# A change to a kernel

A Trainium2 kernel in raw Bass. Each change is traced through the code before it is run; then its result is given, and at the end why.

## The inputs

From the reference program:

~~~python
D_MODEL = 1024
BATCH = 1
SEQ = 256
DEPTH = 2
CTX_LEN = 256
GRID_W = 64
N_MOD = 9
D_FF = 2816
NORM_EPS = 1e-6
RWKV_HEAD = 64
D_RWKV = 3 * D_MODEL // 4
RWKV_HEADS = D_RWKV // RWKV_HEAD
DECAY_RANK = 64
ICLR_RANK = 64
GATE_RANK = 128
DECAY_SCALE = 0.606531
GN_EPS = 64e-5
D_FOURIER = D_MODEL // 4
FOURIER_GROUPS = 4
FOURIER_GROUP = D_FOURIER // FOURIER_GROUPS
D_A_IN = 3 * D_RWKV + DECAY_RANK + ICLR_RANK + GATE_RANK
D_EVEN_IN = D_A_IN + D_FOURIER
D_MIX_EVEN = D_RWKV + D_FOURIER
D_CONV = 3 * D_MODEL // 4
CONV_WIDTH = 31
POOL_WIDTHS = (2, 4, 8, 16)
D_POOL = D_MODEL // 4
POOL_GROUP = D_POOL // len(POOL_WIDTHS)
D_ODD_IN = 2 * D_CONV + D_POOL
D_MIX_ODD = D_CONV + D_POOL
DN_ALPHA = (2.0 * DEPTH) ** 0.25
DN_BETA = (8.0 * DEPTH) ** -0.25
LN_EPS = 1e-5
RG_WIDTH = D_MODEL
RG_BLOCKS = 16
RG_BLOCK = RG_WIDTH // RG_BLOCKS
CONV_W = 4
RG_C = 8.0
GLA_HEADS = 4
GLA_DK = (D_MODEL // 2) // GLA_HEADS
GLA_DV = D_MODEL // GLA_HEADS
GLA_RANK = 16
MLA_V = 128
def setup_inputs(seed=0):
    out = dict(first_inputs(seed))
    for name, value in second_inputs(seed + 1).items():
        if name != "x":
            out[name + "_2"] = value
    return out
def setup_inputs(seed=0):
    import zlib
    import numpy as np
    out = dict(_drawn_inputs(seed))
    spreads = {}
    factors = {'ctx': 3.627,
     'c_ctx': 5.616,
     'e_k_k': 6.907,
     'e_gn_w': 6.038,
     'e_gn_b': 8.0,
     'o_conv_b': 8.0,
     'o_cnorm_g': 4.989,
     'o_pool_scale': 3.985,
     'mod_b_2': 4.684,
     'conv_b_2': 8.0,
     'rg_ba_2': 31.733,
     'rg_bx_2': 8.0,
     'gla_wa2_2': 3.402,
     'gla_ba_2': 8.0,
     'gla_norm_g_2': 8.0,
     'q_norm_g_2': 8.0,
     'kv_norm_g_2': 8.0}
    for name, (base, spread) in spreads.items():
        noise = np.random.default_rng([zlib.crc32(name.encode()), seed]).standard_normal(out[name].shape)
        drawn = base * np.exp(spread * noise) if base else spread * noise
        out[name] = __import__('jax').numpy.asarray(drawn.astype(out[name].dtype))
    for name, factor in factors.items():
        out[name] = (out[name] * factor).astype(out[name].dtype)
    return out
~~~

## The kernel

This version passes the check below. Parts that the changes do not touch are left out, as marked.

~~~python
from contextlib import ExitStack
import numpy as np
import concourse.bass as bass
from concourse import mybir
ALU = mybir.AluOpType
ACT = mybir.ActivationFunctionType
AX = mybir.AxisListType
F32 = mybir.dt.float32
I32 = mybir.dt.int32
P = 128
D = 1024
DT = D // P
S = 256
# ... lines 14 to 18 left out
PRE = 4
PRE_COLS = 512
PRE_TILES = PRE * PRE_COLS // P
GROUP = 4
SLOT = FT * 2 * P
HD = 64
RT = 6
# ... lines 26 to 43 left out
def constant_table():
    parts, at, n = [], {}, 0
    def add(name, a):
        nonlocal n
        full = np.zeros((P, a.shape[1]), np.float32)
        full[:a.shape[0]] = a
        parts.append(full)
        at[name] = (n, a.shape[1])
        n += a.shape[1]
    add("ident", np.eye(P))
    add("ones", np.ones((P, P)))
# ... lines 55 to 61 stand in the diff
    for w in (2, 4, 8, 16):
        m = np.zeros((S, S))
# ... lines 64 to 69 left out
    up = [i[:, None] < i[None, :], i[:, None] > i[None, :]]
    eye = np.eye(HD, dtype=bool)
# ... lines 72 to 78 left out
    reset = np.ones((P, S))
# ... lines 80 to 86 left out
    f = (np.float32(10000.0) ** (-np.arange(h, dtype=np.float32) / np.float32(h))).astype(np.float32)
    add("freq", np.concatenate([f, f])[:, None])
# ... lines 89 to 98 stand in the diff
    def __init__(self, names):
        self.names = names
        self.first = [0]
        for of in names:
# ... lines 103 to 107 left out
        self.eng, self.sem, self.n = eng, sem, 0
# ... lines 109 to 115 left out
def build(nc, t, out, table_at, stop=None):
    stop = STOP if stop is None else stop
    with ExitStack() as ctx:
        def sb(name, shape, dt=F32):
            return ctx.enter_context(nc.sbuf_tensor(name, shape, dt))
        def sem(name):
            return ctx.enter_context(nc.semaphore(name))
# ... lines 123 to 125 left out
        X = sb("X", [P, 2, DT, S])
        Y = sb("Y", [P, DT, 2 * S])
        ARENA = sb("ARENA", [P, AR])
        W = [sb(f"W{i}", [P, SLOT]) for i in range(2)]
        ADAW = sb("ADAW", [P, 2, GROUP, D])
        CB = sb("CB", [P, 2, D])
        JUNK = sb("JUNK", [P, D])
        SIL = sb("SIL", [P, 2, 2 * S])
# ... lines 134 to 138 left out
        PSF = ctx.enter_context(nc.psum_tensor("PS", [P, 8 * 512], F32))
        PS = [PSF[:, 512 * i:512 * (i + 1)] for i in range(8)]
# ... lines 141 to 150 left out
        PIECES = 4
        def tab(name):
            a, n = table_at[name]
            return CT[:, a:a + n]
        def vec(name, i, n=1):
            a = VEC_AT[name] + i
            return VEC[:, a:a + n]
        ident, ones = tab("ident"), tab("ones")
        eps = {e: tab("eps")[:, k:k + 1] for k, e in enumerate(("rms", "gn", "ln", "rms2", "one", "zero", "halfpi"))}
# ... lines 160 to 167 left out
        s_acc = sem("modulation_group_done")
        s_junk = sem("products_thrown_away")
        s_w = [sem(f"weights_loaded{i}") for i in range(2)]
        s_mm = sem("dense_tile_done")
        s_ev = sem("dense_tile_read")
# ... lines 173 to 179 left out
        s_dve = sem("vector_chain")
        s_act = sem("scalar_chain")
        plan = []
        count = {"w": 0, "t": PRE, "silu": 0}
# ... lines 184 to 188 left out
            sec["ends"] = [sec["t0"] + tiles * (j + 1) for j in range(PAIRS)]
# ... lines 190 to 196 left out
        def proj(chunks):
            sec = dict(kind="proj", chunks=chunks, w0=count["w"], t0=count["t"])
            sec["ends"], n = [], sec["t0"]
            for _, tiles in chunks:
                n += len(tiles)
                sec["ends"].append(n)
            sec["t1"] = n
            count["w"] += len(chunks)
            count["t"] = n
            plan.append(sec)
            return sec
# ... lines 208 to 216 left out
        def wide(c, kt, cols=2 * P):
            return wslot(c)[:, 0:kt * cols].rearrange("p (k n) -> p k n", k=kt)
        HP = 2 * HD
        R_ = region(0, [RT, S])
        V_ = region(1536, [RT, S])
        K_ = region(3072, [RT, S])
        WA = region(4608, [S])
        GD = region(4864, [S])
        U_ = region(5120, [2, S])
        KD = [region(5632 + 1536 * d, [RT, S]) for d in range(2)]
        KA = [region(8704 + 1536 * d, [RT, S]) for d in range(2)]
        Q_ = [region(11776 + 1560 * d, [RT, 4, HD + 1]) for d in range(2)]
        ZP = region(14896, [2, S + 2])
# ... lines 230 to 251 stand in the diff
            return t_[:, UNIT * k:UNIT * (k + n)]
# ... lines 253 to 266 left out
        def half(g):
# ... lines 268 to 295 left out
        s_mix = sem("mixer_weights_loaded")
# ... lines 297 to 304 stand in the diff
        s_pf = [sem(f"first_product_done{t}") for t in range(NT)]
        s_vd = [sem(f"scan_vector_read{t}") for t in range(NT)]
        s_vf = [sem(f"first_product_masked{t}") for t in range(NT)]
        s_va = [sem(f"scan_scalar_read{t}") for t in range(NT)]
# ... lines 309 to 315 stand in the diff
                eng.wait_ge(s_pp[t], e_pe.after(n, e_pe.names[n][-1]))
# ... lines 317 to 352 stand in the diff
                c = sec["w0"] + j
                pe.wait_ge(s_w[c % 2], 32 * (c // 2 + 1))
                kt, n_ = src.shape[1], src.shape[2]
                for q in tiles:
                    pe.wait_ge(s_ev, idx - 3)
                    x = rhs(idx - sec["t0"])
                    m_ = min(P, n_ - q * P)
                    for k in range(kt):
                        last = mm(PS[idx % 4][0:m_, 0:S], wide(c, kt, n_)[:, k, q * P:q * P + m_], x(k),
                                  start=(k == 0), stop=(k == kt - 1))
                    last.then_inc(s_mm, 1)
                    idx += 1
        def rwkv_scan_pe(pe, mm, seq):
            lat = seq == 1
# ... lines 367 to 419 left out
            for n in range(n0, n0 + CH):
# ... lines 421 to 481 left out
                for t in range(NT):
# ... lines 483 to 485 left out
                    products(t, 1, True, (KHT, VT1), (BHT, UU1)).then_inc(s_pp[t], 1)
# ... lines 487 to 550 stand in the diff
                    c = n % CH if d == 0 else CH - 1 - n % CH
                    ex, inc = (0, 1) if d == 0 else (1, 0)
                    end = inc + (HD - 1 if d == 0 else 0)
# ... lines 554 to 574 left out
            for n in range(n0, n0 + CH):
# ... lines 576 to 594 left out
                for t in range(NT):
                    act.wait_ge(s_pp[t], e_pe.after(n, "KBT"))
                    A(part(KHT, t), flat(t, 1, 0), ACT.Copy)
                    A(part(BHT, t), flat(t, 1, 1), ACT.Copy, scale=-1.0).then_inc(s_va[t], 1)
# ... lines 599 to 617 left out
                    out(UU1, t, 0).then_inc(s_va[t], 1)
# ... lines 619 to 677 stand in the diff
                return tab(name).rearrange("p (d e) -> p d e", d=2).unsqueeze(1).to_broadcast([P, TQ, 2, HD])
# ... lines 679 to 685 left out
            def first_b(t, n):
                dve.wait_ge(s_pf[t], e_first.after(n, "B0"))
                of = flat(t, 1).rearrange("p (q d e) -> p q d e", q=TQ, d=2)
                V.tensor_tensor(cols4(MD)[:, qs(t)], of, mask("mblk"), ALU.mult).then_inc(s_vf[t], 1)
# ... lines 690 to 695 left out
            n0 = CH * seq
# ... lines 697 to 700 left out
            for n in range(n0, n0 + CH):
# ... lines 702 to 731 left out
                    out(Q1, t, 0).then_inc(s_vd[t], 1)
# ... lines 733 to 738 stand in the diff
                for t in range(NT):
# ... lines 740 to 747 left out
                for t in range(NT):
                    dve.wait_ge(s_pp[t], e_pe.after(n, "ST"))
                    if lat:
                        dve.wait_ge(s_pp[t], e_pe.after(n, "Y"))
# ... lines 752 to 757 left out
                    if lat:
                        for f in range(2):
                            c = n % CH if f == 0 else CH - 1 - n % CH
# ... lines 761 to 766 stand in the diff
            def chunk(n, d):
                c = n % CH if d == 0 else CH - 1 - n % CH
                return slice(c * HD, (c + 1) * HD)
# ... lines 770 to 816 left out
        def rwkv_dve(dve, V, link, ph):
            m = mixers["rwkv"]
            DS = 0.606531
            link(V.tensor_scalar(MU[:, 0], vec("e_mu", 0, 20), -1.0, 1.0, ALU.mult, ALU.add))
            link(V.tensor_scalar(MU[:, 1], vec("e_mu", 0, 20), 0.5, None, ALU.mult))
            link(V.tensor_scalar(OKA[:, :], vec("e_k_a", 0, RT), -1.0, 1.0, ALU.mult, ALU.add))
# ... lines 823 to 825 left out
            V.memset(Q_[0], 0.0).then_inc(s_shift, 1)
            dve.wait_ge(s_shift, 1)
# ... lines 828 to 922 stand in the diff
                idx = sec["t0"] + i
# ... lines 924 to 926 left out
            dve.wait_ge(s_ev, sec["t1"])
# ... lines 928 to 943 left out
        def conv_plan():
            w = t["o_w_in"][0].rearrange("(k p) n -> p k n", p=P)
            def cols(a):
                return w[:, :, a:a + 2 * P]
# ... lines 948 to 955 left out
            def first(sp):
                sp.wait_ge(s_ev, m["pin"]["t0"])
                for g in range(4):
                    sp.dma_start(POOLW[(g % 2) * HD:(g % 2 + 1) * HD, g // 2], t["o_pool_w"][0, g]).then_inc(s_cw, 16)
# ... lines 960 to 1113 left out
            def cols(a, n_=2 * P):
                return w[:, :, a:a + n_]
# ... lines 1116 to 1338 left out
                    ins = V.tensor_tensor_scan(BC[:, h], tab("reset"), LA[:, h], 0.0, ALU.mult, ALU.add)
# ... lines 1340 to 1637 left out
        mixers = {}
        few = [1, 0, 1, 1, 0, 1, 0, 1, 1, 0, 1] + [1] * 4
        F = [ffn(f1[0], d1[0], 2 * S, [2, 1, 1, 2, 1, 1, 2, 1, 1, 1, 1] + [3, 2, 2, 2], 0, 2, 0.5)]
# ... lines 1641 to 1651 left out
        ends = [e for sec in plan for e in sec["ends"]]
        group0 = 0
        for sec in F:
# ... lines 1655 to 1659 left out
        def add(kind, *args):
            phases.append((kind, *args))
# ... lines 1662 to 1664 left out
        def sum_squares(T, scale, e, centred=False):
# ... lines 1666 to 1735 left out
        def _(sp):
# ... lines 1737 to 1743 left out
            def load_gu(sec, j, u):
                c = sec["w0"] + u
                for g in range(2):
                    sp.dma_start(gate_up(c)[:, g], sec["gu"][:, :, bass.ds(j * (2 * P) + g * FF, 2 * P)])\
                      .then_inc(s_w[c % 2], 16)
            def load_down(sec, j, u):
                c = sec["w0"] + PAIRS + u
                for g in range(2):
                    ks = slice(g * PAIRS, (g + 1) * PAIRS)
                    sp.dma_start(wide(c, FT)[:, ks], sec["down"][:, ks, bass.ds(j * (2 * P), 2 * P)])\
                      .then_inc(s_w[c % 2], 16)
            for sec in plan:
                if sec["w0"] > last_chunk:
                    continue
                if sec["kind"] == "ffn":
# ... lines 1759 to 1762 left out
                    with steps(sp, 2, PAIRS - 1, 2) as j:
                        for u in range(2):
                            sp.wait_ge(s_mm, j * per + (base + per * (u - 1)))
# ... lines 1766 to 1771 left out
                else:
                    if "first" in sec:
                        sec["first"](sp)
                    for j, (src, tiles) in enumerate(sec["chunks"]):
# ... lines 1776 to 1778 left out
                        ns = slice(0, n)
                        halves = [(slice(0, kt // 2), ns), (slice(kt // 2, kt), ns)] if kt > 1 else \
# ... lines 1781 to 1786 stand in the diff
                ks = slice(DT // PIECES * i, DT // PIECES * (i + 1))
                sp.wait_ge(s_xr, n_final - PIECES + 1 + i)
                sp.dma_start(out[:, ks.start * S:ks.stop * S], X[:, 0, ks].rearrange("p k n -> p (k n)")).then_inc(s_out, 16)
            sp.wait_ge(s_out, 16 * PIECES)
        @block.gpsimd
        def _(pool):
            for g, (layer, tile) in enumerate(ADA_GROUPS):
# ... lines 1794 to 1805 stand in the diff
                    pool.wait_ge(s_acc, g - 1)
# ... lines 1807 to 1809 left out
        def _(pe):
# ... lines 1811 to 1823 left out
            def ffn(sec, n_y):
                T, w0, t0, per = sec["T"], sec["w0"], sec["t0"], sec["per"]
                def unit(u, dyn):
                    c = w0 + u
                    n_w = 32 * (c // 2 + 1)
                    pe.wait_ge(s_w[c % 2], n_w if dyn is None else dyn * 16 + n_w)
# ... lines 1830 to 1957 left out
        def _(dve):
# ... lines 1959 to 2087 left out
            def center(n_ns, n_x):
# ... lines 2089 to 2091 left out
                for i in range(PIECES):
                    x = X[:, 0, kt * i:kt * (i + 1)]
                    V.tensor_tensor(x, x, RS[:, 0:S].unsqueeze(1).to_broadcast([P, kt, S]),
                                    ALU.subtract).then_inc(s_xr, 1)
# ... lines 2096 to 2120 left out
            for ph in phases:
                kind, args = ph[0], ph[1:]
# ... lines 2123 to 2127 left out
                elif kind == "mix":
                    mixers[args[0]]["dve"](dve, V, link, ph)
                elif kind in ("gates", "rms", "scaled", "modulate", "center", "layer_norm"):
# ... lines 2131 to 2137 stand in the diff
    import concourse.bacc as bacc
    from concourse.bass_utils import run_bass_kernel_spmd
    nc = bacc.Bacc("TRN2", target_bir_lowering=False, num_devices=1)
    table, table_at = constant_table()
    arrays, t = {}, {}
    laid = {name: inputs[name] for name in INPUTS}
# ... lines 2144 to 2149 stand in the diff
    laid["xT"] = both.transpose(3, 0, 2, 1).reshape(P, 2 * DT * S)
    w = [np.asarray(a) for a in (*inputs["ada_w"], *inputs["mod_w_2"])]
# ... lines 2152 to 2164 left out
~~~

## The check

Each version is built for the chip and then run in the instruction-level simulator with its race detector on. The run must end, and the outputs must be finite and agree with the reference within bounds. A version can fail by a data race, a semaphore race, a deadlock, NaN or inf, wrong values, a read of memory that it has not written, or a refusal by the build. The simulator fills memory that was never written with NaN and refuses most reads of bytes that still belong to an earlier tile.

## Change 1, to the kernel above

~~~diff
--- before.py
+++ after.py
@@ -55,7 +55,7 @@
     half = np.kron(np.eye(2), np.ones((HD, HD)))
     add("half", half)
     a = 2 * np.pi * np.outer(np.arange(HD), np.arange(HD)) / HD
-    add("four_c", np.concatenate([np.kron(np.eye(2), np.cos(a)), np.kron(np.eye(2), np.sin(a))], 1) / np.sqrt(S * HD))
+    four_c = np.concatenate([np.kron(np.eye(2), np.cos(a)), np.kron(np.eye(2), np.sin(a))], 1) / np.sqrt(S * HD)
     b = 2 * np.pi * (np.outer(np.arange(S), np.arange(S)) % S) / S
     four_n = np.concatenate([np.cos(b)[:P], np.cos(b)[P:], -np.sin(b)[:P], -np.sin(b)[P:]], 1)
     pool = []
@@ -89,10 +89,13 @@
     q = np.arange(P)
     add("causal", np.concatenate([(np.arange(S)[None] > q[:, None]) * -3.0e38,
                                   (np.arange(S)[None] > q[:, None] + P) * -3.0e38], 1))
-    add("gla_mask", (i[:, None] <= i[None, :]).astype(float))
+    head = (np.arange(RT * P) // HD)[:, None] == np.arange(2 * RT)[None, :]
+    add("heads", head.reshape(RT, P, 2 * RT).transpose(1, 0, 2).reshape(P, RT * 2 * RT))
+    add("spread", head.T)
     add("eps", np.tile(np.array([[1e-6, 64e-5, 1e-5 / ALPHA ** 2, 1e-5, 1.0, 0.0, np.pi / 2]]), (P, 1)))
     at["resident"] = (0, n)
     add("four_n", four_n)
+    add("four_c", four_c)
     add("pool", np.concatenate(pool, 1))
     return np.concatenate(parts, 1).astype(np.float32), at
 class Events:
@@ -230,22 +233,22 @@
         P65 = region(15412, [4, HD + 1])
         SG = SIL[:, 0, :].rearrange("p (a b) -> p a b", a=2)
         TS = SIL[:, 1, 0:S]
-        T1 = W[0][:, 0:1536].rearrange("p (m t) -> p m t", m=RT)
-        T2 = W[1][:, 0:1536].rearrange("p (m t) -> p m t", m=RT)
-        WUP = W[0][:, 1536:3072].rearrange("p (d n) -> p d n", d=2)
+        CN = SIL[0:2 * RT, 1, S:2 * S]
         YF = Y[:, :, :].rearrange("p a b -> p (a b)")
-        GUP, FN = YF[:, 0:768], YF[:, 768:1792]
-        PT1 = YF[:, 1792:3328].rearrange("p (m t) -> p m t", m=RT)
-        PT2 = KA[0]
+        GUP, FN, FC = YF[:, 0:768], YF[:, 768:1792], YF[:, 1792:2048]
+        PT1 = YF[:, 2048:3584].rearrange("p (m t) -> p m t", m=RT)
+        PT2, BON = KA[0], KD[0]
         F1 = KA[1].rearrange("p m t -> p (m t)")[:, 0:1024].rearrange("p (a b c) -> p a b c", a=2, b=2)
         ZO = region(11776, [DT, S])
-        YO = X[:, 1, 0:RT]
+        YO, FO = X[:, 1, 0:RT], X[:, 1, RT:DT]
         MU = sb("MU", [P, 2, 20])
         OKA = sb("OKA", [P, RT])
         WC = sb("WC", [P, 2, RT, 2])
         NT, TQ, CH = 2, RT // 2, 4
         UNIT = RT * 2 * HD
         AWF = ADAW[:, :, :, :].rearrange("p a b c -> p (a b c)")
+        T1 = AWF[:, 0:RT * S].rearrange("p (m t) -> p m t", m=RT)
+        WUP_REST = AWF[:, 2 * GROUP * D - 512:2 * GROUP * D]
         CBF = CB[:, :, :].rearrange("p a b -> p (a b)")
         def unit(i, n=1):
             t_, k = (W[0], i) if i < 7 else (W[1], i - 7) if i < 14 else (AWF, i - 14) if i < 24 else (CBF, i - 24)
@@ -297,8 +300,12 @@
         s_shift = sem("tile_shifted")
         s_tanh = sem("tanh_ready")
         s_scan = sem("decay_scanned")
-        s_kk = sem("keys_scaled")
         s_sq2 = sem("key_squares_ready")
+        s_ka = sem("rates_scaled")
+        s_kd = sem("direction_keys_ready")
+        s_kp = sem("key_norm_product_done")
+        s_nr = sem("key_norms_ready")
+        s_cn = sem("head_norms_inverted")
         s_feat = sem("features_ready")
         s_init = sem("scan_buffers_cleared")
         s_pp = [sem(f"scan_product_done{t}") for t in range(NT)]
@@ -309,7 +316,10 @@
         s_ex = [sem(f"exps_ready{t}") for t in range(NT)]
         s_po = [sem(f"scan_pool_done{t}") for t in range(NT)]
         s_post = sem("bonus_terms_ready")
+        s_pm = sem("post_product_done")
+        s_pd = sem("post_product_read")
         s_pa = sem("post_activations_ready")
+        s_zo = sem("mixed_heads_ready")
         def scan_over(eng, seq):
             n = CH * (seq + 1) - 1
             for t in range(NT):
@@ -317,36 +327,60 @@
                 eng.wait_ge(s_vd[t], e_dve.after(n, e_dve.names[n][-1]))
                 eng.wait_ge(s_va[t], e_act.after(n, "UU1"))
                 eng.wait_ge(s_po[t], e_pool.after(n, "ET2I"))
+        FRONT = [([18, 6, 7], [8, 9, 10, 11, 12, 13], [14, 15, 16, 17]),
+                 ([18, 19, 6, 7], [8, 9, 10, 11, 0, 1], [2, 3, 4, 5, 12, 13, 14, 15, 16, 17, 20, 21])]
+        SPREAD_AFTER = [1, 0]
+        def front_at(seq, t0):
+            first, middle, last = FRONT[seq]
+            at, n = {}, t0
+            for f in first:
+                at[f] = n
+                n += 1
+            for i, f in enumerate(middle):
+                at[f], at["up", 2 * i], at["up", 2 * i + 1] = n, n + 1, n + 3
+                n += 5
+            for f in last:
+                at[f] = n
+                n += 1
+            return at, n
         def rwkv_plan():
             w = t["e_w_in"][0].rearrange("(k p) n -> p k n", p=P)
-            def cols(a, n=2 * P):
-                return w[:, :, a:a + n]
-            m = dict(pa=proj([(cols(256 * j), [0, 1]) for j in range(3, 9)] + [(cols(2304, P), [0])]))
-            m["fa"] = count["t"]
-            count["t"] += 27
-            m["pb"] = proj([(cols(256 * j), [0, 1]) for j in range(11)])
-            m["fb"] = count["t"]
-            count["t"] += 27
-            m["post"] = count["t"]
-            count["t"] += 3 * 4 + 2 + 1
+            def front(seq):
+                at, end = front_at(seq, count["t"])
+                first, middle, last = FRONT[seq]
+                tiles = first + middle + last
+                chunks, ends = [], []
+                while tiles:
+                    n_ = 1 if seq == 0 and tiles[0] == 18 else 2
+                    a = tiles[0] * P
+                    chunks.append((w[:, :, a:a + n_ * P], list(range(n_))))
+                    ends.append(at[tiles[n_ - 1]] + 1)
+                    tiles = tiles[n_:]
+                sec = dict(kind="proj", chunks=chunks, w0=count["w"], t0=count["t"], t1=end, ends=ends, at=at)
+                count["w"] += len(chunks)
+                count["t"] = end
+                plan.append(sec)
+                return sec
+            m = dict(pa=front(0))
+            m["pb"] = front(1)
             wo = t["e_w_out"][0].rearrange("(k p) n -> p k n", p=P)
             m["pc"] = proj([(wo[:, :, 256 * j:256 * (j + 1)], [0, 1]) for j in range(4)])
             m["t1"] = count["t"]
-            m["pa"]["then"] = lambda sp: rwkv_ups(sp, m["pa"]["t1"])
+            def ups(sp):
+                sp.wait_ge(s_acc, F[1]["group0"])
+                sp.dma_start(JUNK[:, :], t["e_ups"][:, 0:D]).then_inc(s_mix, 16)
+                sp.dma_start(WUP_REST, t["e_ups"][:, D:2 * RT * P]).then_inc(s_mix, 16)
+            m["pa"]["after"] = {1: ups}
             m["pb"]["first"] = lambda sp: scan_over(sp, 0)
             m["pc"]["first"] = lambda sp: scan_over(sp, 1)
             def then(sp):
-                rwkv_ups(sp, m["pb"]["t1"])
+                sp.wait_ge(s_mm, m["pb"]["t1"])
                 sp.dma_start(GUP, t["e_g_up"][0]).then_inc(s_mix, 16)
                 a, n_ = table_at["four_n"]
-                sp.dma_start(FN, t["table"][:, a:a + n_]).then_inc(s_mix, 16)
+                sp.dma_start(YF[:, 768:2048], t["table"][:, a:a + n_ + table_at["four_c"][1]]).then_inc(s_mix, 16)
             m["pb"]["then"] = then
             m.update(pe=rwkv_pe, act=rwkv_act, dve=rwkv_dve)
             return m
-        def rwkv_ups(sp, t1):
-            sp.wait_ge(s_mm, t1)
-            sp.dma_start(WUP[0:HD], t["e_w_up"][0].rearrange("d r n -> r d n")).then_inc(s_mix, 16)
-            sp.dma_start(WUP[HD:P], t["e_a_up"][0].rearrange("d r n -> r d n")).then_inc(s_mix, 16)
         def proj_pe(pe, mm, sec, rhs):
             idx = sec["t0"]
             for j, (src, tiles) in enumerate(sec["chunks"]):
@@ -487,64 +521,99 @@
                     if lat:
                         pe.wait_ge(s_vd[t], e_dve.after(n, "UU0"))
                         products(t, 0, False, (MST, keys(n, 1)), (VT0, ARK), (UU0, ARB[n % 2])).then_inc(s_pp[t], 1)
+        def spread(mm, banks, done):
+            for g, b in enumerate(banks):
+                for q in range(2):
+                    last = mm(PS[b][:, q * S:(q + 1) * S], tab("spread")[0:2 * RT, (2 * g + q) * P:(2 * g + q + 1) * P], CN,
+                              start=True, stop=True)
+                last.then_inc(done, 1)
         def rwkv_pe(pe, mm, ph):
             m = mixers["rwkv"]
             pe.wait_ge(s_y, ph[2])
             for seq in range(2):
                 sec = m["pa" if seq == 0 else "pb"]
+                at = sec["at"]
+                first, middle, last = FRONT[seq]
+                order = first + middle + last
                 off = S if seq == 0 else 0
-                proj_pe(pe, mm, sec, lambda i: lambda k: Y[:, k, off:off + S])
-                idx = m["fa" if seq == 0 else "fb"]
-                pe.wait_ge(s_tanh, seq + 1)
-                pe.wait_ge(s_mix, 32 if seq == 0 else 96)
-                for d in range(2):
-                    for q in range(RT):
-                        for h in (slice(0, HD), slice(HD, P)):
-                            pe.wait_ge(s_ev, idx - 3)
-                            mm(PS[idx % 4][:, 0:S], WUP[h, d, q * P:(q + 1) * P], WA[h], start=True, stop=True)\
-                                .then_inc(s_mm, 1)
-                            idx += 1
+                def tile(f):
+                    n_ = order.index(f)
+                    j, q = ((n_ + 1) // 2, (n_ + 1) % 2) if seq == 0 and n_ else divmod(n_, 2)
+                    if seq == 0:
+                        j, q = (0, 0) if n_ == 0 else (1 + (n_ - 1) // 2, (n_ - 1) % 2)
+                    c = sec["w0"] + j
+                    pe.wait_ge(s_w[c % 2], 32 * (c // 2 + 1))
+                    pe.wait_ge(s_ev, at[f] - 3)
+                    cols = sec["chunks"][j][0].shape[2]
+                    for k in range(DT):
+                        last_ = mm(PS[at[f] % 4][:, 0:S], wide(c, DT, cols)[:, k, q * P:(q + 1) * P], Y[:, k, off:off + S],
+                                   start=(k == 0), stop=(k == DT - 1))
+                    last_.then_inc(s_mm, 1)
+                def up(i):
+                    w = JUNK[:, i * P:(i + 1) * P] if i < 8 else WUP_REST[:, (i - 8) * P:(i - 7) * P]
+                    for j, h in enumerate((slice(0, HD), slice(HD, P))):
+                        idx = at["up", i] + j
+                        pe.wait_ge(s_ev, idx - 3)
+                        mm(PS[idx % 4][:, 0:S], w[h], WA[h], start=True, stop=True).then_inc(s_mm, 1)
+                for f in first:
+                    tile(f)
+                for i, f in enumerate(middle):
+                    tile(f)
+                    if i == 0:
+                        pe.wait_ge(s_tanh, 1 if seq == 0 else 2)
+                        pe.wait_ge(s_mix, 32)
+                    up(2 * i)
+                    up(2 * i + 1)
                 pe.wait_ge(s_sq2, seq + 1)
-                for g in range(3):
-                    pe.wait_ge(s_ev, idx - 3)
-                    mm(PS[idx % 4][:, :], tab("half"), T1[:, 2 * g:2 * g + 2, :], start=True, stop=True).then_inc(s_mm, 1)
-                    idx += 1
-                pe.wait_ge(s_ev, idx)
+                for q in range(RT):
+                    last_ = mm(PS[4][0:2 * RT, 0:S], tab("heads")[:, 2 * RT * q:2 * RT * (q + 1)], T1[:, q],
+                               start=(q == 0), stop=(q == RT - 1))
+                last_.then_inc(s_kp, 1)
+                for i, f in enumerate(last):
+                    tile(f)
+                    if i == SPREAD_AFTER[seq]:
+                        pe.wait_ge(s_cn, seq + 1)
+                        spread(mm, (5, 6, 7), s_kp)
+                pe.wait_ge(s_ev, sec["t1"])
                 rwkv_scan_pe(pe, mm, seq)
                 scan_over(pe, seq)
-            idx = m["post"]
-            for r in range(3):
-                if r:
-                    pe.wait_ge(s_pa if r == 1 else s_post, 1)
-                for g in range(3):
-                    pe.wait_ge(s_ev, idx - 3)
-                    src = YO if r == 0 else PT1
-                    mm(PS[idx % 4][:, :], tab("half"), src[:, 2 * g:2 * g + 2, :], start=True, stop=True)\
-                        .then_inc(s_mm, 1)
-                    idx += 1
-            pe.wait_ge(s_pa, 2)
             for g in range(3):
-                pe.wait_ge(s_ev, idx - 3)
+                mm(PS[g][:, :], tab("half"), YO[:, 2 * g:2 * g + 2, :], start=True, stop=True).then_inc(s_pm, 1)
+            pe.wait_ge(s_post, 3)
+            for g in range(3):
+                mm(PS[3 + g][:, :], tab("half"), PT1[:, 2 * g:2 * g + 2, :], start=True, stop=True).then_inc(s_pm, 1)
+            pe.wait_ge(s_tanh, 3)
+            pe.wait_ge(s_mix, 64)
+            for g, b in enumerate((6, 7, 0)):
+                if b == 0:
+                    pe.wait_ge(s_pd, 1)
                 for q in range(2):
-                    last = mm(PS[idx % 4][:, q * S:(q + 1) * S], GUP[:, (2 * g + q) * P:(2 * g + q + 1) * P], GD,
+                    last = mm(PS[b][:, q * S:(q + 1) * S], GUP[:, (2 * g + q) * P:(2 * g + q + 1) * P], GD,
                               start=True, stop=True)
-                last.then_inc(s_mm, 1)
-                idx += 1
-            pe.wait_ge(s_ev, idx)
+                last.then_inc(s_pm, 1)
+            pe.wait_ge(s_pa, 1)
+            pe.wait_ge(s_pd, 4)
+            for q in range(RT):
+                last = mm(PS[3][0:2 * RT, 0:S], tab("heads")[:, 2 * RT * q:2 * RT * (q + 1)], PT2[:, q],
+                          start=(q == 0), stop=(q == RT - 1))
+            last.then_inc(s_pm, 1)
             for tt in range(2):
+                pe.wait_ge(s_pd, 2 + tt)
                 for g in range(2):
-                    last = mm(PS[idx % 4][:, g * S:(g + 1) * S], U_[:, g, tt * P:(tt + 1) * P], tab("four_c"),
-                              start=True, stop=True)
-                last.then_inc(s_mm, 1)
-                idx += 1
-            pe.wait_ge(s_ev, idx)
+                    last = mm(PS[1 + tt][:, g * S:(g + 1) * S], U_[:, g, tt * P:(tt + 1) * P], FC, start=True, stop=True)
+                last.then_inc(s_pm, 1)
+            pe.wait_ge(s_pd, 6)
+            pe.wait_ge(s_cn, 3)
+            spread(mm, (4, 5, 3), s_pm)
+            pe.wait_ge(s_pa, 4)
             for g in range(2):
                 for n_, (tt, sc_) in enumerate(((0, 0), (1, 0), (0, 1), (1, 1))):
-                    last = mm(PS[idx % 4][:, g * S:(g + 1) * S], F1[:, tt, g, sc_ * P:(sc_ + 1) * P],
+                    last = mm(PS[1][:, g * S:(g + 1) * S], F1[:, tt, g, sc_ * P:(sc_ + 1) * P],
                               FN[:, (2 * sc_ + tt) * S:(2 * sc_ + tt + 1) * S], start=(n_ == 0), stop=(n_ == 3))
-            last.then_inc(s_mm, 1)
-            pe.wait_ge(s_ev, m["pc"]["t0"])
-            proj_pe(pe, mm, m["pc"], lambda i: lambda k: ZO[:, k])
+            last.then_inc(s_pm, 1)
+            pe.wait_ge(s_zo, 1)
+            pe.wait_ge(s_pa, 5)
+            proj_pe(pe, mm, m["pc"], lambda i: lambda k: ZO[:, k] if k < RT else FO[:, k - RT])
         def rwkv_scan_act(act, A, seq):
             def exps(t, n):
                 for d in range(2):
@@ -619,59 +688,68 @@
         def rwkv_act(act, A, link, ph):
             m = mixers["rwkv"]
             nsh = 0
+            def target(f):
+                return R_[:, f] if f < 6 else K_[:, f - 6] if f < 12 else V_[:, f - 12] if f < 18 else WA if f == 18 else GD
             for seq in range(2):
                 sec = m["pa" if seq == 0 else "pb"]
-                n_tiles = sec["t1"] - sec["t0"]
-                for i in range(n_tiles):
-                    idx = sec["t0"] + i
-                    act.wait_ge(s_mm, idx + 1)
-                    if seq == 1 and i >= 20:
-                        A(U_[:, i - 20], PS[idx % 4][:, 0:S], ACT.Copy).then_inc(s_ev, 1)
-                        continue
+                at = sec["at"]
+                first, middle, last = FRONT[seq]
+                def tile(f):
+                    nonlocal nsh
+                    ps = PS[at[f] % 4][:, 0:S]
+                    act.wait_ge(s_mm, at[f] + 1)
+                    if f >= 20:
+                        A(U_[:, f - 20], ps, ACT.Copy).then_inc(s_ev, 1)
+                        return
                     act.wait_ge(s_shift, max(nsh, 1))
                     nsh += 1
-                    A(ZP[:, nsh % 2, 1:S + 1], PS[idx % 4][:, 0:S], ACT.Copy).then_inc(s_ev, 1)
-                act.wait_ge(s_shift, nsh + 1)
-                A(WA[0:HD], WA[0:HD], ACT.Tanh).then_inc(s_tanh, 1)
-                idx = m["fa" if seq == 0 else "fb"]
-                for d in range(2):
-                    for q in range(RT):
-                        i = 12 * seq + 6 * d + q
-                        act.wait_ge(s_mm, idx + 1)
-                        if i >= 2:
-                            act.wait_ge(s_scan, i - 1)
-                        A(SG[:, i % 2], PS[idx % 4][:, 0:S], ACT.Sigmoid, bias=vec("e_w0", RT * d + q))\
-                            .then_inc(s_ev, 1)
-                        act.wait_ge(s_mm, idx + 2)
-                        A(KA[d][:, q], PS[(idx + 1) % 4][:, 0:S], ACT.Sigmoid, bias=vec("e_a0", RT * d + q))\
-                            .then_inc(s_ev, 1)
-                        idx += 2
-                act.wait_ge(s_kk, seq + 1)
-                A(T1, K_, ACT.Square).then_inc(s_sq2, 1)
-                for g in range(3):
+                    A(ZP[:, nsh % 2, 1:S + 1], ps, ACT.Copy, scale=MU[:, 1, f:f + 1])
+                    A(target(f), ps, ACT.Copy, scale=MU[:, 0, f:f + 1]).then_inc(s_ev, 1)
+                def up(i):
+                    d, q = divmod(i, RT)
+                    idx = at["up", i]
                     act.wait_ge(s_mm, idx + 1)
-                    A(T2[:, 2 * g:2 * g + 2], PS[idx % 4][:, :].rearrange("p (a b) -> p a b", a=2), ACT.Sqrt)\
-                        .then_inc(s_ev, 1)
-                    idx += 1
-                act.wait_ge(s_feat, seq + 1)
+                    if 12 * seq + i >= 2:
+                        act.wait_ge(s_scan, 12 * seq + i - 1)
+                    A(SG[:, i % 2], PS[idx % 4][:, 0:S], ACT.Sigmoid, bias=vec("e_w0", i)).then_inc(s_ev, 1)
+                    act.wait_ge(s_mm, idx + 2)
+                    A(KA[d][:, q], PS[(idx + 1) % 4][:, 0:S], ACT.Sigmoid, bias=vec("e_a0", i)).then_inc(s_ev, 1)
+                for i, f in enumerate(first):
+                    tile(f)
+                    if f == 18:
+                        act.wait_ge(s_shift, nsh + 1)
+                        A(WA[0:HD], WA[0:HD], ACT.Tanh).then_inc(s_tanh, 1)
+                    if f == 19:
+                        act.wait_ge(s_shift, nsh + 1)
+                        A(GD, GD, ACT.Sigmoid).then_inc(s_tanh, 1)
+                for i, f in enumerate(middle):
+                    tile(f)
+                    if f == 11:
+                        n_keys = nsh
+                    up(2 * i)
+                    up(2 * i + 1)
+                act.wait_ge(s_shift, n_keys + 1)
+                for q in range(RT):
+                    ins = A(T1[:, q], K_[:, q], ACT.Square, scale=vec("e_k_k", q))
+                ins.then_inc(s_sq2, 1)
+                for i, f in enumerate(last):
+                    tile(f)
+                    if i == 0:
+                        act.wait_ge(s_kp, 4 * seq + 1)
+                        A(CN, PS[4][0:2 * RT, 0:S], ACT.Sqrt).then_inc(s_nr, 1)
+                act.wait_ge(s_scan, 12 * (seq + 1))
                 rwkv_scan_act(act, A, seq)
                 scan_over(act, seq)
-            act.wait_ge(s_ev, m["post"] + 3)
-            A(PT1, YO, ACT.Square).then_inc(s_pa, 1)
-            idx = m["post"] + 3
-            for g in range(3):
-                act.wait_ge(s_mm, idx + 1)
-                ins = A(PT2[:, 2 * g:2 * g + 2], PS[idx % 4][:, :].rearrange("p (a b) -> p a b", a=2), ACT.Sqrt,
-                        bias=eps["gn"], scale=1.0 / HD)
-                ins.then_inc(s_ev, 1)
-                idx += 1
-            A(GD, GD, ACT.Sigmoid).then_inc(s_pa, 1)
-            idx = m["post"] + 12
+            act.wait_ge(s_pd, 3)
+            A(PT2, YO, ACT.Square).then_inc(s_pa, 1)
+            act.wait_ge(s_pm, 10)
+            A(CN, PS[3][0:2 * RT, 0:S], ACT.Sqrt, bias=eps["gn"][0:2 * RT], scale=1.0 / HD).then_inc(s_pa, 1)
             for tt in range(2):
-                act.wait_ge(s_mm, idx + 1)
-                A(F1[:, tt], PS[idx % 4][:, :].rearrange("p (a b) -> p a b", a=2), ACT.Copy).then_inc(s_ev, 1)
-                idx += 1
-        def rwkv_scan_dve(dve, V, seq):
+                act.wait_ge(s_pm, 11 + tt)
+                A(F1[:, tt], PS[1 + tt][:, :].rearrange("p (a b) -> p a b", a=2), ACT.Copy).then_inc(s_pa, 1)
+            act.wait_ge(s_pm, 16)
+            A(FO, PS[1][:, :].rearrange("p (a b) -> p a b", a=2), ACT.Copy).then_inc(s_pa, 1)
+        def rwkv_scan_dve(dve, V, link, seq):
             lat = seq == 1
             eye = tab("eye64")
             def mask(name):
@@ -733,6 +811,13 @@
                 for t in range(NT):
                     dve.wait_ge(s_pp[t], e_pe.after(n, "TI"))
                     out(TI, t, 0).then_inc(s_vd[t], 1)
+                if lat and n - n0 < 3:
+                    two = slice(2 * (n - n0), 2 * (n - n0) + 2)
+                    link(V.tensor_tensor(PT1[:, two], KD[0][:, two], KD[1][:, two], ALU.add))
+                    link(V.tensor_tensor(PT1[:, two], PT1[:, two], R_[:, two], ALU.mult))
+                    for q in range(two.start, two.stop):
+                        ins = V.tensor_scalar(PT1[:, q], PT1[:, q], vec("e_r_k", q), None, ALU.mult)
+                    ins.then_inc(s_post, 1)
                 if more:
                     for t in range(NT):
                         first_b(t, n + 1)
@@ -761,6 +846,20 @@
                             y = YO[:, qs(t), c * HD:(c + 1) * HD]
                             ins = V.tensor_tensor(y, outs(t, 0)[:, :, f], y, ALU.add)
                         ins.then_inc(s_vd[t], 1)
+        def rwkv_keys_pool(pool, seq):
+            at = mixers["rwkv"]["pa" if seq == 0 else "pb"]["at"]
+            G = nc.gpsimd
+            before = 0 if seq == 0 else sum(f < 20 for of in FRONT[0] for f in of)
+            order = [f for of in FRONT[seq] for f in of if f < 20]
+            for i in range(2 * RT):
+                d, q = divmod(i, RT)
+                pool.wait_ge(s_ev, at["up", i] + 2)
+                pool.wait_ge(s_shift, before + order.index(6 + q) + 2)
+                G.tensor_scalar(KD[d][:, q], KA[d][:, q], vec("e_k_a", q), OKA[:, q:q + 1], ALU.mult, ALU.add)\
+                    .then_inc(s_ka, 1)
+                pool.wait_ge(s_ka, 2 * RT * seq + i + 1)
+                G.tensor_tensor(KD[d][:, q], KD[d][:, q], K_[:, q], ALU.mult).then_inc(s_kd, 1)
+            pool.wait_ge(s_kd, 2 * RT * (seq + 1))
         def rwkv_scan_pool(pool, seq):
             lat = seq == 1
             G = nc.gpsimd
@@ -828,95 +927,83 @@
             nsh = 0
             for seq in range(2):
                 sec = m["pa" if seq == 0 else "pb"]
-                kinds = list(range(6, 19)) if seq == 0 else list(range(20))
-                for i, f in enumerate(kinds):
-                    idx = sec["t0"] + i
+                at = sec["at"]
+                first, middle, last = FRONT[seq]
+                def tile(f):
+                    nonlocal nsh
+                    if f >= 20:
+                        return
                     nsh += 1
                     z = ZP[:, nsh % 2]
                     o = R_[:, f] if f < 6 else K_[:, f - 6] if f < 12 else V_[:, f - 12] if f < 18 else WA if f == 18 \
                         else GD
-                    dve.wait_ge(s_ev, idx + 1)
+                    dve.wait_ge(s_ev, at[f] + 1)
                     link(V.tensor_tensor(TS, z[:, 0:S], z[:, 2:S + 2], ALU.add))
-                    link(V.tensor_scalar(o, z[:, 1:S + 1], MU[:, 0, f:f + 1], None, ALU.mult))
-                    V.scalar_tensor_tensor(o, TS, MU[:, 1, f:f + 1], o, ALU.mult, ALU.add).then_inc(s_shift, 1)
+                    V.tensor_tensor(o, TS, o, ALU.add).then_inc(s_shift, 1)
                     dve.wait_ge(s_shift, nsh + 1)
-                idx = m["fa" if seq == 0 else "fb"]
-                for d in range(2):
-                    for q in range(RT):
-                        i = 12 * seq + 6 * d + q
-                        dve.wait_ge(s_ev, idx + 1)
-                        link(V.tensor_tensor_scan(TS, tab("reset"), SG[:, i % 2], 0.0, ALU.mult, ALU.add))
-                        ts4 = TS.rearrange("p (c e) -> p c e", c=4)
-                        if d == 0:
-                            V.tensor_scalar(Q_[0][:, q, :, 1:HD + 1], ts4, -DS, None, ALU.mult).then_inc(s_scan, 1)
-                        else:
-                            link(V.tensor_scalar(P65[:, :, 1:HD + 1], ts4, -DS, None, ALU.mult))
-                            V.tensor_tensor(Q_[1][:, q], P65[:, :, HD:HD + 1].to_broadcast([P, 4, HD + 1]), P65,
-                                            ALU.subtract).then_inc(s_scan, 1)
-                        dve.wait_ge(s_scan, i + 1)
-                        idx += 2
-                dve.wait_ge(s_ev, idx)
-                for d in range(2):
-                    for q in range(RT):
-                        ins = V.tensor_scalar(KD[d][:, q], KA[d][:, q], vec("e_k_a", q), OKA[:, q:q + 1], ALU.mult,
-                                              ALU.add)
-                    link(ins)
-                    link(V.tensor_tensor(KD[d], KD[d], K_, ALU.mult))
-                for q in range(RT):
-                    ins = V.tensor_scalar(K_[:, q], K_[:, q], vec("e_k_k", q), None, ALU.mult)
-                ins.then_inc(s_kk, 1)
-                idx += 3
-                dve.wait_ge(s_kk, seq + 1)
-                dve.wait_ge(s_ev, idx)
-                link(V.tensor_scalar(T2, T2, 1e-12, None, ALU.max))
-                link(V.reciprocal(T2, T2))
-                link(V.tensor_tensor(K_, K_, T2, ALU.mult))
+                def up(i):
+                    d, q = divmod(i, RT)
+                    dve.wait_ge(s_ev, at["up", i] + 1)
+                    link(V.tensor_tensor_scan(TS, tab("reset"), SG[:, i % 2], 0.0, ALU.mult, ALU.add))
+                    ts4 = TS.rearrange("p (c e) -> p c e", c=4)
+                    if d == 0:
+                        V.tensor_scalar(Q_[0][:, q, :, 1:HD + 1], ts4, -DS, None, ALU.mult).then_inc(s_scan, 1)
+                    else:
+                        link(V.tensor_scalar(P65[:, :, 1:HD + 1], ts4, -DS, None, ALU.mult))
+                        V.tensor_tensor(Q_[1][:, q], P65[:, :, HD:HD + 1].to_broadcast([P, 4, HD + 1]), P65,
+                                        ALU.subtract).then_inc(s_scan, 1)
+                    dve.wait_ge(s_scan, 12 * seq + i + 1)
+                for f in first:
+                    tile(f)
                 if seq == 1:
-                    link(V.memset(YO, 0.0))
-                V.tensor_tensor(KA[0], KA[0], K_, ALU.mult)
-                V.tensor_tensor(KA[1], KA[1], K_, ALU.mult).then_inc(s_feat, 1)
-                dve.wait_ge(s_feat, seq + 1)
-                rwkv_scan_dve(dve, V, seq)
+                    V.memset(YO, 0.0)
+                for i, f in enumerate(middle):
+                    tile(f)
+                    up(2 * i)
+                    up(2 * i + 1)
+                for i, f in enumerate(last):
+                    tile(f)
+                    if i == 0:
+                        dve.wait_ge(s_nr, seq + 1)
+                        link(V.tensor_scalar(CN, CN, 1e-12, None, ALU.max))
+                        V.reciprocal(CN, CN).then_inc(s_cn, 1)
+                    if i == SPREAD_AFTER[seq] + 1:
+                        dve.wait_ge(s_kd, 12 * (seq + 1))
+                        dve.wait_ge(s_kp, 4 * (seq + 1))
+                        for q in range(RT):
+                            ins = V.scalar_tensor_tensor(K_[:, q], K_[:, q], vec("e_k_k", q),
+                                                         PS[5 + q // 2][:, (q % 2) * S:(q % 2 + 1) * S], ALU.mult, ALU.mult)
+                        link(ins)
+                        V.tensor_tensor(KA[0], KA[0], K_, ALU.mult)
+                        V.tensor_tensor(KA[1], KA[1], K_, ALU.mult).then_inc(s_feat, 1)
+                        dve.wait_ge(s_feat, seq + 1)
+                rwkv_scan_dve(dve, V, link, seq)
                 scan_over(dve, seq)
-            idx = m["post"]
             for g in range(3):
-                dve.wait_ge(s_mm, idx + 1)
+                dve.wait_ge(s_pm, g + 1)
                 yg = YO[:, 2 * g:2 * g + 2]
-                pv = PS[idx % 4][:, :].rearrange("p (a b) -> p a b", a=2)
-                ins = V.scalar_tensor_tensor(yg, pv, -1.0 / HD, yg, ALU.mult, ALU.add)
-                ins.then_inc(s_ev, 1)
-                idx += 1
-            dve.wait_ge(s_ev, idx)
-            dve.wait_ge(s_ev, idx + 3)
-            idx += 3
-            link(V.reciprocal(PT2, PT2))
-            link(V.tensor_tensor(YO, YO, PT2, ALU.mult))
+                pv = PS[g][:, :].rearrange("p (a b) -> p a b", a=2)
+                V.scalar_tensor_tensor(yg, pv, -1.0 / HD, yg, ALU.mult, ALU.add).then_inc(s_pd, 1)
+            for g in range(3):
+                dve.wait_ge(s_pm, 4 + g)
+                pv = PS[3 + g][:, :].rearrange("p (a b) -> p a b", a=2)
+                V.tensor_tensor(BON[:, 2 * g:2 * g + 2], V_[:, 2 * g:2 * g + 2], pv, ALU.mult).then_inc(s_pd, 1)
+            dve.wait_ge(s_pa, 2)
+            V.reciprocal(CN, CN).then_inc(s_cn, 1)
+            dve.wait_ge(s_pd, 6)
+            dve.wait_ge(s_pm, 9)
             for q in range(RT):
-                ins = V.tensor_scalar(YO[:, q], YO[:, q], vec("e_gn_w", q), vec("e_gn_b", q), ALU.mult, ALU.add)
+                gate = PS[(6, 7, 0)[q // 2]][:, (q % 2) * S:(q % 2 + 1) * S]
+                V.scalar_tensor_tensor(YO[:, q], YO[:, q], vec("e_gn_w", q), gate, ALU.mult, ALU.mult)
+                ins = V.scalar_tensor_tensor(BON[:, q], BON[:, q], vec("e_gn_b", q), gate, ALU.add, ALU.mult)
             link(ins)
-            link(V.tensor_tensor(PT1, KD[0], KD[1], ALU.add))
-            link(V.tensor_tensor(PT1, PT1, R_, ALU.mult))
-            for q in range(RT):
-                ins = V.tensor_scalar(PT1[:, q], PT1[:, q], vec("e_r_k", q), None, ALU.mult)
-            ins.then_inc(s_post, 1)
-            dve.wait_ge(s_post, 1)
-            for g in range(3):
-                dve.wait_ge(s_mm, idx + 1)
-                pv = PS[idx % 4][:, :].rearrange("p (a b) -> p a b", a=2)
-                V.tensor_tensor(PT2[:, 2 * g:2 * g + 2], V_[:, 2 * g:2 * g + 2], pv, ALU.mult).then_inc(s_ev, 1)
-                idx += 1
-            dve.wait_ge(s_ev, idx)
-            link(V.tensor_tensor(YO, YO, PT2, ALU.add))
-            for g in range(3):
-                dve.wait_ge(s_mm, idx + 1)
-                pv = PS[idx % 4][:, :].rearrange("p (a b) -> p a b", a=2)
-                V.tensor_tensor(ZO[:, 2 * g:2 * g + 2], YO[:, 2 * g:2 * g + 2], pv, ALU.mult).then_inc(s_ev, 1)
-                idx += 1
-            idx += 2
-            dve.wait_ge(s_mm, idx + 1)
-            V.tensor_copy(ZO[:, 6:8], PS[idx % 4][:, :].rearrange("p (a b) -> p a b", a=2)).then_inc(s_ev, 1)
-            idx += 1
-            dve.wait_ge(s_ev, idx)
+            for g, b in enumerate((4, 5, 3)):
+                dve.wait_ge(s_pm, 13 + g)
+                yg = YO[:, 2 * g:2 * g + 2]
+                pv = PS[b][:, :].rearrange("p (a b) -> p a b", a=2)
+                link(V.tensor_tensor(yg, pv, yg, ALU.mult))
+                ins = V.tensor_tensor(ZO[:, 2 * g:2 * g + 2], yg, BON[:, 2 * g:2 * g + 2], ALU.add)
+            ins.then_inc(s_zo, 1)
             proj_add(dve, V, m["pc"])
         def proj_add(dve, V, sec):
             for i in range(DT):
@@ -1781,6 +1868,8 @@
                             [(slice(0, 1), slice(0, n // 2)), (slice(0, 1), slice(n // 2, n))]
                         for ks, cs in halves:
                             sp.dma_start(wide(c, kt, n)[:, ks, cs], src[:, ks, cs]).then_inc(s_w[c % 2], 16)
+                        if j in sec.get("after", {}):
+                            sec["after"][j](sp)
                     if "then" in sec:
                         sec["then"](sp)
             for i in range(PIECES):
@@ -1794,12 +1883,11 @@
                 if g == 0:
                     pool.wait_ge(s_mm, PRE)
                 if g == F[1]["group0"]:
-                    pool.wait_ge(s_feat, 1)
-                    rwkv_scan_pool(pool, 0)
-                    scan_over(pool, 0)
-                    pool.wait_ge(s_feat, 2)
-                    rwkv_scan_pool(pool, 1)
-                    scan_over(pool, 1)
+                    for seq in range(2):
+                        rwkv_keys_pool(pool, seq)
+                        pool.wait_ge(s_feat, seq + 1)
+                        rwkv_scan_pool(pool, seq)
+                        scan_over(pool, seq)
                     for i, name in enumerate(("c", "c_2")):
                         pool.dma_start(CB[:, i], t[name].to_broadcast([P, D])).then_inc(s_c2, 16)
                 if g >= 2:
@@ -2131,7 +2219,7 @@
                     dict(gates=gates, rms=rms, scaled=scaled, modulate=modulate, center=center,
                          layer_norm=layer_norm)[kind](*args)
 INPUTS = ["ffn1_w_gu", "ffn1_w_down", "ffn2_w_gu", "ffn2_w_down", "ffn_in_2", "ffn_out_2",
-          "e_w_in", "e_w_up", "e_a_up", "e_g_up", "e_w_out", "o_w_in", "o_pool_w", "o_w_out", "positions_2",
+          "e_w_in", "e_g_up", "e_w_out", "o_w_in", "o_pool_w", "o_w_out", "positions_2",
           "even_w_in_2", "rg_wa_2", "rg_wx_2", "gla_wa2_2", "even_w_out_2", "odd_w_in_2", "w_q_up_2", "w_kv_up_2",
           "odd_w_out_2"]
 def kernel(**inputs):
@@ -2144,6 +2232,8 @@
     for name in ("c", "c_ctx", "c_2"):
         laid[name] = np.asarray(inputs[name]).reshape(1, D)
     laid["table"] = table
+    ups = [np.asarray(inputs[name])[0].transpose(1, 0, 2).reshape(HD, 2 * RT * P) for name in ("e_w_up", "e_a_up")]
+    laid["e_ups"] = np.concatenate(ups, 0)
     rows = np.concatenate([np.asarray(inputs[name]).reshape(-1, P) for name, _ in VEC_LIST], 0)
     laid["vectors"] = rows.T
     both = np.stack([np.asarray(inputs[name]).reshape(S, DT, P) for name in ("x", "ctx")])
~~~

### Trace

1. The hunks in the diff's order.
- Table: `four_c` moves behind `four_n`, outside `resident`. `gla_mask` goes; `heads` (72 columns) and `spread` (768) come in.
- Buffers: `CN` in SIL partitions 0-11, `FC` in YF, `PT1` at YF 2048-3584, `BON = KD[0]`, `FO = X[:, 1, 6:8]`, `T1` at AWF 0-1536, `WUP_REST` at AWF 7680-8192. `T2` and `WUP` go.
- Semaphores: `s_kk` goes; `s_ka`, `s_kd`, `s_kp`, `s_nr`, `s_cn`, `s_pm`, `s_pd`, `s_zo` are added.
- Plan: `front_at` interleaves tiles and up-products on banks idx % 4. The up weights load once, into JUNK and `WUP_REST`.
- PE: head sums go to bank 4, spreads to 5, 6, 7, and the post part uses fixed banks.
- ACT: two scaled copies per tile, squares, `CN` root. The wait on `s_feat` becomes one on `s_scan`.
- DVE: shorter shift, earlier features, bonus inside scan 1, new post part.
- Pool: `rwkv_keys_pool` before each scan.
- SP and host: an `after` hook, `e_ups`, a shorter INPUTS.

2. Table shapes. `head` is [768, 12]. Reshape and transpose give [128, 72], so slice q is [128, 12]. `head.T` is [12, 768], and `add` pads it to 128 rows. `tab("spread")[0:12, ...]` against `CN` [12, 256] gives 128 output partitions. The heads product is [12, 256] in bank 4. `four_n` is 1024 wide and `four_c` 256, adjacent, and `YF[:, 768:2048]` is 1280 wide. This closes. Resident growth is 840 columns less 256 and less the mask, a few KiB at most; AR and other allocations are left out, so no total can be formed. Other uses of `gla_mask` would also lie in left-out lines.

3. Indices. Seq 0: 3 + 6*5 + 4 = 37. Seq 1: 4 + 30 + 12 = 46. With t0 = n, tile 18 is n, 6 is n+1, 7 is n+2, 8 is n+3; up 0 takes n+4 and n+5, up 1 n+6 and n+7, and tile 9 is n+8. PE increments `s_mm` in that order, and ACT `s_ev` likewise. Each product waits `s_ev >= idx - 3`, the read of idx - 4 in its bank. Chunks for seq 0 are [18], [6,7], ..., [16,17]: the final `j, q` assignment gives chunk 0, then 1 + (n_-1)//2. Seq 1 has 11 pairs, each of adjacent columns. `ends` uses the last tile of each chunk plus one. Closed.

4. Up weights. Each host array becomes [64, 1536], and the pair makes 128 rows. Index i = 6d + q: 0-7 in JUNK, 8-11 in `WUP_REST`. Could ADAW or JUNK still be in use? SP waits `s_acc >= F[1]["group0"]`, and Pool loads that group only after both scans. Scan units 14-23 end at 10*768 = 7680, exactly where `WUP_REST` starts, so the weights survive to seq 1. `s_mix` is 32 after two DMAs and 64 after the next two, matching PE's waits. T1's ACT write is ordered behind those DMAs through PE and `s_mm`.

5. Token shift. ACT writes ZP = MU1*ps and the target = MU0*ps; only the second increments `s_ev`. DVE waits `at[f] + 1`, adds neighbours and then the target: the old formula. Is the first copy done? The Trainium skill's page on PSUM gives ScalarE a strict FIFO, and the copies run in that order ahead of the increment. ZP alternates by nsh % 2, and `s_shift >= nsh` frees the slot two back. MU is written before `s_shift` reaches 1. WA is complete before Tanh, because ACT waits nsh + 1. In seq 1 tile 19 adds the third `s_tanh`, which the gate product awaits.

6. Decay products. ACT for i = 2 waits `s_scan >= 1`, for the last of seq 1 (i = 11) 22; SG slot i % 2 was last read by scan i-2. DVE follows the same order. No cycle appears.

7. Pool keys. The seq 0 order is 18, 6, 7, ...; key 0 has position 1 and waits `s_shift >= 3`, which is initial 1 plus two tiles. Seq 1 starts at 13: position 2 waits 17, being 1 + 13 + 3. `s_ev >= at["up", i] + 2` covers the rate. `s_ka` is waited before the dependent multiply, so the warning about Pool instructions without a barrier is met. DVE waits `s_kd` of 12 or 24 before changing K_ or KA, so Pool reads raw keys.

8. Key norms. ACT squares K_ after `n_keys + 1`. PE adds one to `s_kp`, ACT roots bank 4, DVE clamps and inverts, and PE spreads: three more, total 4. Seq 1 waits 5, then 8. PE waits `s_cn` after last[1] in seq 0 and last[0] in seq 1; DVE inverts after last[0]. No deadlock. Scaling inside Square equals the former product with `e_k_k`. DVE takes one tensor from PSUM per instruction, which is legal.

9. Does an early `s_feat` let a scan begin too soon? In seq 1 it comes after tile 3, with ten tiles left. Pool can then enter `rwkv_scan_pool` while PE still reads W and V_ is unfinished. ACT no longer waits `s_feat`, only `s_scan`, though its last tile waits for PE's last weight read. DVE enters its scan after its own final shift, and PE only after `s_ev >= t1`. Whether Pool's first write or its first read of V_, or PE's first write to banks 5-7, is gated by an event after DVE's last tile lies in left-out lines (367-419, 770-816). This stays open.

10. Bonus inside scan 1. `two` covers 0:2, 2:4, 4:6, and `s_post` ends at 3. Does PT1 overwrite Y still read for tiles 20 and 21, which DVE skips? DVE has waited for PE's `TI` event, and PE entered the scan after those products. The DMAs into YF fill 0-2048, disjoint from PT1. The bonus read KD, R_ and the scalar only after the scan before, so their values are stable through it.

11. Post semaphores. `s_pm`: 1-3 means, 4-6 bonus, 7-9 gates, 10 variance, 11-12 Fourier, 13-15 spread, 16 final. `s_pd`: 1-3 for YO, 4-6 for BON. Bank 0 is reused after `s_pd` 1, bank 3 after 4, banks 1 and 2 after 2 and 3, and 4 and 5 after 6. Bank 3's second reuse follows `s_cn` 3, hence ACT's root. Bank 1's last reuse follows `s_pa` 4. The output projection waits `s_zo` and `s_pa` 5, which cover every read of banks 0-3. DVE changes YO only after `s_pa` 2, behind the square. Waits run PE to DVE to ACT to PE forward only.

12. Post values. YO becomes centred*w*gate*inverse deviation, and BON becomes (bonus + b)*gate. Their sum is the old (normalised*w + b + bonus)*gate. BON reuses KD[0] after its last reads. FO takes X[:, 1, 6:8], the context stream whose first six tiles already served as YO. ZO lies over Q_, whose readers ended with the scan. YO's early memset precedes the accumulations on DVE, with waited increments between.

13. Weighing. No fault is certain in the printed lines. The riskiest new access is the scan starting around the early `s_feat`, step 9; printed lines close it only for DVE by its own order, for PE on banks 0-3 by `pe.wait_ge(s_ev, sec["t1"])`, and for ACT against the weights by its last `s_mm` wait. An unordered access there would be a data race, the main alternative, with SBUF space behind it. The forecast is a pass.

Verdict before the run: it passes the check (chance of passing: 66 in 100).

### Result

The version passed the check. It also gave the right result on a Trainium2 chip.

## Why change 1 passed

A near version failed with a data race:

~~~text
RaceCondition: Single-core race (core 0)
READ(SIL) without proper synchronization with prior op WRITE(SIL) which is Activation instruction #328, but this READ is only synchronized with Activation instructions through #327.
Prior Instruction I-11478 : ACT Activation wait:S[key_norm_product_done]>=5 out=[dt.float32@SIL_set+768:[[1024, 12], [1, 256]]] in=[dt.float32@PS_set+2048:[[4096, 12], [1, 256]], 0, 1, 0] func=ActivationFunctionType.Sqrt  update:S[key_norm_product_done]++1
[cut]
~~~

From that version to this one:

~~~diff
--- before.py
+++ after.py
@@ -305,4 +305,5 @@
         s_kd = sem("direction_keys_ready")
         s_kp = sem("key_norm_product_done")
+        s_nr = sem("key_norms_ready")
         s_cn = sem("head_norms_inverted")
         s_feat = sem("features_ready")
@@ -736,5 +737,5 @@
                     if i == 0:
                         act.wait_ge(s_kp, 4 * seq + 1)
-                        A(CN, PS[4][0:2 * RT, 0:S], ACT.Sqrt).then_inc(s_kp, 1)
+                        A(CN, PS[4][0:2 * RT, 0:S], ACT.Sqrt).then_inc(s_nr, 1)
                 act.wait_ge(s_scan, 12 * (seq + 1))
                 rwkv_scan_act(act, A, seq)
@@ -964,10 +965,10 @@
                     tile(f)
                     if i == 0:
-                        dve.wait_ge(s_kp, 4 * seq + 2)
+                        dve.wait_ge(s_nr, seq + 1)
                         link(V.tensor_scalar(CN, CN, 1e-12, None, ALU.max))
                         V.reciprocal(CN, CN).then_inc(s_cn, 1)
                     if i == SPREAD_AFTER[seq] + 1:
                         dve.wait_ge(s_kd, 12 * (seq + 1))
-                        dve.wait_ge(s_kp, 5 * (seq + 1))
+                        dve.wait_ge(s_kp, 4 * (seq + 1))
                         for q in range(RT):
                             ins = V.scalar_tensor_tensor(K_[:, q], K_[:, q], vec("e_k_k", q),
~~~

The near version broke the key-norm hand-over, where two engines raised one semaphore over two sequences. In the version that passed, `s_kp` is raised only by PE: one for the head sums and three for `spread`, so 4 per sequence. ACT's `act.wait_ge(s_kp, 4 * seq + 1)` asks 1 and 5. DVE's later wait asks 4 and 8. The root is signalled apart by `then_inc(s_nr, 1)`, and DVE asks `s_nr` for 1 and 2 before touching `CN`.

In the near version the root also raised `s_kp`, making 5 per sequence, while two waits still stepped by 4. Sequence 0 ended at 5. In sequence 1 the PE head product raised it to 6, which met DVE's `4 * seq + 2` = 6 without the root. The message names the prior write, the Sqrt I-11478 into SIL with `>=5`, and a read ordered only through Activation #327. The reader is likely DVE's clamp of `CN`. The Sqrt's own wait for 5 was also already met before the sequence 1 head sums; the message does not report that.

The deciding rule, from the code's counts and the message: a wait must need an increment that follows the write it guards, one that the semaphore's other increments cannot stand in for.

The trace in hindsight. Step 8 decided it: it counted `s_kp` as 1, then 4, and "Seq 1 waits 5, then 8", all correct, though it did not test the separate `s_nr`. Step 11 is false in "DVE changes YO only after `s_pa` 2": DVE also subtracts the means from YO earlier, raising `s_pd` 1 to 3, and ACT's square waits `s_pd` 3. Step 9 left open, on left-out lines, whether the early `s_feat` starts a scan too soon. The result settles this for the simulator, and also settles space and other uses of `gla_mask` from step 2. The chip run gave right values, which alone does not prove ordering there.

To carry over. When a semaphore is reused over several passes of a loop, recount every engine's increments per pass and check that each wait's threshold cannot be met without the guarded write.
